# A change to a kernel

A Trainium2 kernel in raw Bass. Each change is traced through the code before it is run; then its result is given, and at the end why.

## The inputs

From the reference program:

~~~python
D_MODEL = 1024
BATCH = 1
SEQ = 1024
DEPTH = 2
DEC_BATCH = 1
DEC_SEQ = 256
PAST_LEN = 128
N_MIXERS = 2
N_CONV_LAYERS = (DEPTH + 1) // 2
N_ATTN_LAYERS = DEPTH // 2
CONV_WIDTH = 31
N_HEADS = 16
HEAD_DIM = D_MODEL // N_HEADS
N_KV_HEADS = 4
GROUP = N_HEADS // N_KV_HEADS
WINDOW = 128
BLOCK = 128
D_FF = 2752
FFN_CONV_WIDTH = 3
LN_EPS = 1e-5
NEG_BIG = -1e30
DEEPNORM_ALPHA = (2.0 * DEPTH) ** 0.25
DEEPNORM_BETA = (8.0 * DEPTH) ** -0.25
kernel_name = "hybrid_conformer_swa_convffn_encoder"
_drawn_inputs = setup_inputs
def setup_inputs(seed: int = 0) -> dict:
    key = jax.random.key(seed)
    ks = jax.random.split(key, 32)
    D, F, KVD = D_MODEL, D_FF, N_KV_HEADS * HEAD_DIM
    nA, nB = N_CONV_LAYERS, N_ATTN_LAYERS
    def nrm(k, shape, scale):
        return jax.random.normal(k, shape, jnp.float32) * scale
    def gain(k, shape):
        return 1.0 + nrm(k, shape, 0.02)
    beta = DEEPNORM_BETA
    w_k = nrm(ks[10], (nB, D, KVD), D ** -0.5)
    w_v = nrm(ks[11], (nB, D, KVD), D ** -0.5 * beta)
    return {
        "x_prompt": nrm(ks[0], (BATCH, SEQ, D), 1.0),
        "x_sample": nrm(ks[1], (DEC_BATCH, DEC_SEQ, D), 1.0),
        "conv_w_pw1": nrm(ks[2], (nA, D, 2 * D), D ** -0.5),
        "conv_b_pw1": nrm(ks[3], (nA, 2 * D), 0.02),
        "conv_w_dw": nrm(ks[4], (nA, CONV_WIDTH, D), CONV_WIDTH ** -0.5),
        "conv_b_dw": nrm(ks[5], (nA, D), 0.02),
        "conv_norm_g": gain(ks[6], (nA, D)),
        "conv_norm_b": nrm(ks[7], (nA, D), 0.02),
        "conv_w_pw2": nrm(ks[8], (nA, D, D), D ** -0.5 * beta),
        "conv_b_pw2": nrm(ks[9], (nA, D), 0.02),
        "attn_w_q": nrm(ks[12], (nB, D, N_HEADS * HEAD_DIM), D ** -0.5),
        "attn_w_kv": jnp.concatenate([w_k, w_v], axis=-1),
        "attn_w_o": nrm(ks[13], (nB, N_HEADS * HEAD_DIM, D), D ** -0.5 * beta),
        "attn_sink": nrm(ks[14], (nB, N_HEADS), 0.5),
        "ffn_w_up": nrm(ks[15], (DEPTH, D, 2 * F), D ** -0.5),
        "ffn_w_dw": nrm(ks[16], (DEPTH, FFN_CONV_WIDTH, 2 * F), FFN_CONV_WIDTH ** -0.5),
        "ffn_b_dw": nrm(ks[17], (DEPTH, 2 * F), 0.02),
        "ffn_w_down": nrm(ks[18], (DEPTH, F, D), F ** -0.5 * beta),
        "ln_mix_g": gain(ks[19], (DEPTH, D)),
        "ln_mix_b": nrm(ks[20], (DEPTH, D), 0.02),
        "ln_ffn_g": gain(ks[21], (DEPTH, D)),
        "ln_ffn_b": nrm(ks[22], (DEPTH, D), 0.02),
    }
def setup_inputs(seed=0):
    import zlib
    import numpy as np
    out = dict(_drawn_inputs(seed))
    spreads = {}
    factors = {'conv_b_pw1': 8.0,
     'conv_b_dw': 6.591,
     'conv_norm_g': 22.647,
     'conv_norm_b': 24.206,
     'conv_b_pw2': 21.607,
     'attn_sink': 8.0,
     'ffn_b_dw': 6.666}
    for name, (base, spread) in spreads.items():
        noise = np.random.default_rng([zlib.crc32(name.encode()), seed]).standard_normal(out[name].shape)
        drawn = base * np.exp(spread * noise) if base else spread * noise
        out[name] = __import__('jax').numpy.asarray(drawn.astype(out[name].dtype))
    for name, factor in factors.items():
        out[name] = (out[name] * factor).astype(out[name].dtype)
    return out
~~~

## The kernel

This version passes the check below. Parts that the changes do not touch are left out, as marked.

~~~python
from contextlib import ExitStack
import concourse.bass as bass
from concourse import mybir
F32 = mybir.dt.float32
F32R = mybir.dt.float32r
I32 = mybir.dt.int32
ALU = mybir.AluOpType
ACT = mybir.ActivationFunctionType
AX_X = mybir.AxisListType.X
P = 128
HALF = 512
RAW = 4
# ... lines 13 to 25 left out
        before = self.n
# ... lines 27 to 31 left out
def trunk(nc, w, out_prompt, out_sample, residual_dram):
    D = w["x_prompt"].shape[2]
    S0, S1 = w["x_prompt"].shape[1], w["x_sample"].shape[1]
    T = S0 + S1
    TT = T // P
    KT = D // P
    T0 = S0 // P
    TAPS = w["conv_w_dw"].shape[1]
    PAD = TAPS // 2
    NKV = 4
    NH = w["attn_sink"].shape[1]
    GROUP = NH // NKV
    HD = D // NH
    KVD = NKV * HD
    F = w["ffn_w_down"].shape[1]
    FT = F // P
    FR = F - FT * P
    DEPTH = w["ffn_w_up"].shape[0]
    NORMS = 2 * DEPTH - 1
    PE_TAPS = 9
    MORE_TAPS = 13
    ALPHA = (2.0 * DEPTH) ** 0.25
    EPS = 1e-5
    SLOPES = [2.0 ** (-8.0 * (h + 1) / NH) for h in range(NH)]
    FAR = 1.0e35
    CHUNKS = [(0, HALF), (HALF, HALF), (S0, S1)]
    assert S0 == 2 * HALF and S1 <= HALF and FR == 64 and D == 2 * HALF and HD == 64
    GROUPS = (FT - 1) // 2
    assert 2 * GROUPS + 1 == FT and GROUPS % 2 == 0
    CONV_COLS = 2 * FT + 1
    UNIT = 2
    B_PW1 = 0
    B_PW2 = B_PW1 + 2 * KT * UNIT
# ... lines 65 to 72 left out
    with ExitStack() as ctx:
        def sb(name, shape, dt=F32, where=ctx):
            return where.enter_context(nc.sbuf_tensor(name, shape, dt))
        def sem(name):
            return ctx.enter_context(nc.semaphore(name))
        XH = sb("x_hi", [P, KT, T], F32R)
        XL = sb("x_lo", [P, KT, T], F32R)
        y = sb("y", [P, TT, D])
        raw = sb("raw_pieces", [P, RAW, HALF])
        WH = sb("w_hi", [P, RING, HALF], F32R)
        WL = sb("w_lo", [P, RING, HALF], F32R)
        ident = sb("ident", [P, P])
        ffn_tab = sb("ffn_conv_table", [P, DEPTH, 4, CONV_COLS])
        conv_tab = sb("conv_table", [P, KT, TAPS])
        chan = sb("channel_table", [P, 5 + 2 * NORMS, KT])
# ... lines 88 to 93 left out
        sink = sb("sink_rows", [P, NH])
# ... lines 95 to 105 left out
        with ExitStack() as a:
            normed = sb("conv_normed", [P, TT, D], where=a)
        with ExitStack() as a:
            ffn_rows = sb("ffn_rows", [CONV_COLS, DEPTH, 4, P], where=a)
            conv_rows = sb("conv_rows", [TAPS, D], where=a)
            chan_rows = sb("chan_rows", [(5 + 2 * NORMS) * KT, P], where=a)
            dist_i = sb("distance_int", [P, 3 * P], I32, where=a)
        with ExitStack() as a:
            gain = sb("gain_rows", [P, D], where=a)
            shift = sb("shift_rows", [P, D], where=a)
            HH = sb("h_hi", [P, 2, T], F32R, where=a)
            HL = sb("h_lo", [P, 2, T], F32R, where=a)
# ... lines 118 to 120 left out
        with ExitStack() as a:
            sb("gain_below", [P, D], where=a)
            sb("shift_below", [P, D], where=a)
            pw2_bias = sb("pw2_bias_rows", [P, D], where=a)
        with ExitStack() as a:
            sb("below_first", [P, 2 * D + T], where=a)
            scaled_tile = [sb("gained_tile0", [P, KT, P], where=a)]
            sb("below_second", [P, 2 * T - D], where=a)
# ... lines 129 to 143 left out
        bank = [ctx.enter_context(nc.psum_tensor(f"bank{i}", [P, HALF], F32)) for i in range(8)]
        raw_landed = [sem(f"raw_landed{i}") for i in range(RAW)]
# ... lines 146 to 148 left out
        x_landed = [sem(f"x_landed{i}") for i in range(TT)]
        tables_landed = sem("tables_landed")
        consts_ready = sem("consts_ready")
        pool_step = sem("pool_step")
        pool_passed = sem("pool_passed")
        tab_turned = sem("tables_turned")
        tab_kept = sem("tables_kept")
# ... lines 156 to 159 left out
        turned_lo = sem("turned_lo")
# ... lines 161 to 216 left out
        av_done = sem("av_done")
        av_hi = sem("av_hi")
        av_lo = sem("av_lo")
        block = ctx.enter_context(nc.Block())
        x_rows = [w["x_prompt"][0, t * P:(t + 1) * P, :] for t in range(T0)] + \
                 [w["x_sample"][0, t * P:(t + 1) * P, :] for t in range(TT - T0)]
        out_rows = [out_prompt[0, t * P:(t + 1) * P, :] for t in range(T0)] + \
                   [out_sample[0, t * P:(t + 1) * P, :] for t in range(TT - T0)]
# ... lines 225 to 230 stand in the diff
        def landed(p):
            return 16 * sum(transfers[p % RAW:p + 1:RAW])
        @block.sync
        def _(sp):
            def slot_free(p, earlier=0):
                if p >= RAW:
                    sp.wait_ge(piece_split, earlier + p - RAW + 1)
            def column_piece(p, mat, col, half, n=4, width=P, earlier=0):
                view = mat.rearrange("(k p) f -> p k f", p=P)
                slot_free(p, earlier)
                sp.dma_start(raw[:, p % RAW, :].rearrange("p (k f) -> p k f", f=width),
                             view[:, n * half:n * (half + 1), bass.ds(col, width)]
                             ).then_inc(raw_landed[p % RAW], 16)
            def paired_piece(p, view, half):
                slot_free(p)
                for s in range(2):
                    dst = raw[:, p % RAW, :].rearrange("p (k s f) -> p k s f", k=4, s=2)
                    sp.dma_start(dst[:, :, s, :], view[:, 4 * half:4 * half + 4, s, :]
                                 ).then_inc(raw_landed[p % RAW], 16)
# ... lines 250 to 256 stand in the diff
                    c, j = p // 4, p % 4
                    sp.wait_ge(piece_split, i * 8 + p - RAW + 1)
                    view = w["conv_w_pw1"][0].rearrange("(k p) f -> p k f", p=P)
                    sp.dma_start(raw[:, p % RAW, :].rearrange("p (k f) -> p k f", f=P),
                                 view[:, 4 * (j % 2):4 * (j % 2) + 4,
                                      bass.ds(i * 2 * P + (j // 2) * D + c * P, P)]
                                 ).then_inc(raw_landed[p % RAW], 16)
            for n in range(2):
                for k in range(KT):
                    row_piece(B_PW2 + n * KT + k, w["conv_w_pw2"][0, cols(k), n * HALF:(n + 1) * HALF])
            def ffn_pieces(layer):
                up, down, base = w["ffn_w_up"][layer], w["ffn_w_down"][layer], FFN_BASE[layer]
                with sp.Fori(0, GROUPS // 2) as i:
                    for g in range(2):
                        for j in range(8):
                            f = 2 * g + j // 4
                            column_piece(base + 12 * g + j, up, i * 4 * P + f * P + (j // 2 % 2) * F,
# ... lines 274 to 279 left out
                for j in range(4):
                    column_piece(p + j, up, (FT - 1) * P + (j // 2) * F, j % 2)
                rest = up.rearrange("(k p) (s f) -> p k s f", p=P, s=2)[:, :, :, FT * P:F]
                for half in range(2):
                    paired_piece(p + 4 + half, rest, half)
                for j in range(4):
                    n = j // 2
                    if j % 2 == 0:
                        row_piece(p + 6 + j, down[(FT - 1) * P:FT * P, n * HALF:(n + 1) * HALF])
                    else:
                        row_piece(p + 6 + j, down[FT * P:F, n * HALF:(n + 1) * HALF], height=FR)
            ffn_pieces(0)
            for j in range(4):
                column_piece(B_KV + j, w["attn_w_kv"][0], (j // 2) * P, j % 2)
            for j in range(4):
                column_piece(B_KV + 4 + j, w["attn_w_kv"][0], KVD, j, n=2, width=KVD)
# ... lines 296 to 300 left out
            for n in range(2):
                for k in range(KT):
                    p = B_O + n * KT + k
                    slot_free(p)
                    for s in range(2):
                        sp.dma_start(raw[s * HD:(s + 1) * HD, p % RAW, :],
                                     o_rows[k // GROUP, s, k % GROUP, :, n * HALF:(n + 1) * HALF]
                                     ).then_inc(raw_landed[p % RAW], 16)
            ffn_pieces(1)
            for t in range(TT):
                sp.wait_ge(out_ready, t + 1)
                sp.dma_start(out_rows[t], y[:, t, :]).then_inc(out_stored, 16)
            sp.wait_ge(out_stored, 16 * TT)
# ... lines 314 to 318 left out
        SCORE_BANKS = (0, 1, 7)
        N_TABLE_DMAS = 8 * DEPTH + 6 + 2 * NORMS
        V_TAPS = TAPS - PE_TAPS
        EARLY = 4
        def more_diag(j):
            where = slice(None), j // TT, cols(j % TT)
            return XH[where], XL[where]
        FT_ALL = FT + 1
# ... lines 327 to 333 stand in the diff
            if r != 1 and t >= RES_SPLIT:
                return residual_pool, (TT - RES_SPLIT) * (r // 2) + t - RES_SPLIT + 1
            return residual_done, [0, RES_SPLIT, RES_SPLIT + TT][r] + t + 1
        SCALED_TILE = [scaled_tile, scaled_end, scaled_tile]
        TILES_TO = [(c0 + n) // P for c0, n in CHUNKS]
        GLU_COL = [PAD, PAD + HALF, PAD + S0 + PAD]
# ... lines 340 to 348 stand in the diff
            same = [b for b in range(m) if b % TT % 8 == m % TT % 8]
            return same[-1] if same else None
        BLOCKS = [(0, 4), (4, 8), (8, TT)]
        H_TILE = [min(t * P // HALF, 2) for t in range(TT)]
        def steps(text):
            out = []
            for item in text.split(","):
                what, j = item.split()
# ... lines 357 to 376 left out
        def _(pool):
            step = Count()
            pool.memset(ident[:], 0.0).then_inc(pool_step, step.one())
            pool.wait_ge(pool_step, step.now())
            pool.affine_select(out=ident[:], in_=ident[:], compare_op=ALU.not_equal, fill=1.0, base=0,
                               pattern=[[-1, P]], channel_multiplier=1).then_inc(consts_ready, 1)
            pool.memset(eps[:], EPS).then_inc(consts_ready, 1)
            def split(p, landed_value, used_value):
                pool.wait_ge(raw_landed[p % RAW], landed_value)
# ... lines 386 to 388 left out
                pool.tensor_copy(WH[:, p % RING, :], raw[:, p % RAW, :]).then_inc(piece_hi, 1)
            def split_low(p, hi_value):
                pool.wait_ge(piece_hi, hi_value)
                pool.tensor_tensor(WL[:, p % RING, :], raw[:, p % RAW, :], WH[:, p % RING, :].bitcast(F32),
# ... lines 393 to 400 left out
            pool.affine_select(out=dist[:], in_=dist[:], compare_op=ALU.is_ge, fill=FAR, base=2 * P,
                               pattern=[[-1, 3 * P]], channel_multiplier=1).then_inc(consts_ready, 1)
# ... lines 403 to 405 left out
            def stretch(first, end):
                rounds = (end - first) // RING
                per = 16 * (RING // RAW) * transfers[first]
# ... lines 409 to 424 left out
            def pool_residual(r):
                pool.wait_ge(gains_ready, r + 1)
                pool.wait_ge(turned_lo, 2 * TT * (r + 2))
# ... lines 428 to 453 left out
        def _(pe):
            owed = [False]
            def product(out, left, right, first, last, uses=0):
                mm = pe.matmul(out, left[0], right[0], start=first, stop=False)
                if owed[0]:
                    mm.then_inc(piece_used, 1)
# ... lines 460 to 466 left out
            def wblock(p, k):
                s = (p + k // 4) % RING
                c = slice((k % 4) * P, (k % 4 + 1) * P)
# ... lines 470 to 472 left out
            def turn_tile(use, t):
                before = [s for s in range(t) if TURN_BANK[use][s] == TURN_BANK[use][t]]
# ... lines 475 to 478 left out
                for half in range(2):
                    if use == 0 and before:
                        pe.wait_ge(turned_lo, 2 * before[-1] + half + 1)
                    for j in range(4):
                        mm = pe.transpose(bank[TURN_BANK[use][t] + half][:, cols(j)],
                                          y[:, t, cols(4 * half + j)], ident[:])
                    mm.then_inc(turned, 1)
            def turn_x(t):
                pe.wait_ge(x_landed[t], 16)
                turn_tile(0, t)
# ... lines 489 to 508 stand in the diff
                    pe.wait_ge(silu_ready, t - 1)
                for k in range(KT):
                    mm = pe.transpose(bank[4 + 2 * (t % 2) + k // 4][:, cols(k % 4)], normed[:, t, cols(k)],
                                      ident[:])
                mm.then_inc(cn_turned, 1)
            def pair_chunk(p, left, right, c0, n, last_chunk, between={}):
                for b, q in ((left, p), (right, p + UNIT)):
                    for k in range(KT):
                        between.get(KT * (q > p) + k, lambda: None)()
                        mm = product(bank[b][:, 0:n], wblock(q, k), xpart(k, c0, n),
                                     k == 0, k == KT - 1, uses=last_chunk and k % 4 == 3)
                return mm
            def conv_taps(c, i, first, more=0):
                pe.wait_ge(diag_ready, i * 2 + c + (2 if more else 1))
                pe.wait_ge(glu_lo_ready, i * 2 + c + 1)
                for ch, (c0, n) in enumerate(CHUNKS):
                    u = 3 * c + ch
                    if not first or u >= 2:
                        pe.wait_ge(acc_ready, i * 6 + u - 1)
                    for j in range(-more, PE_TAPS):
                        at = GLU_COL[ch] - PAD + V_TAPS + j
                        left = (diag[:, 0, j, :], diag[:, 1, j, :]) if j >= 0 else more_diag(more + j)
# ... lines 531 to 537 stand in the diff
                        s = 3 * c + ch
                        if first and c == 0:
                            pe.wait_ge(turned_lo, 2 * TILES_TO[ch])
                        if ch == 0:
                            pe.wait_ge(piece_split, i * 8 + 4 * c + 4)
                        if not first or s >= 3:
                            pe.wait_ge(glu_done, i * 6 + s - 2)
                        turns = [range(TILES_TO[0], TILES_TO[1]), range(TILES_TO[1], TT)]
# ... lines 546 to 551 stand in the diff
                        conv_taps(0, i, first)
                    elif not first:
                        conv_taps(1, i - 1, False)
            rounds(KT // 2, pw1_round)
            conv_taps(1, KT // 2 - 1, False, more=MORE_TAPS)
            pe.wait_ge(conv_done, KT)
            for t in range(TT):
                if t >= 2:
                    pe.wait_ge(ct_kept, t - 1)
                for k in range(KT):
                    mm = pe.transpose(bank[2 * (t % 2) + k // 4][:, cols(k % 4)], conv[:, k, cols(t)], ident[:])
                mm.then_inc(ct_turned, 1)
            def out_projection(base, use, between=None):
                norm = 2 * use
                turns = {(4, 4): 0, (4, 6): 1, (8, 0): 2, (8, 4): 3}
                for n in range(2):
                    for t0, t1 in BLOCKS:
                        for k in range(KT):
                            p = base + n * KT + k
                            pe.wait_ge(piece_split, p + 1)
                            for t in range(t0, t1):
# ... lines 573 to 577 left out
                                mm = product(bank[t % 8][:, :], xpart(k, t * P, P),
                                             (WH[:, p % RING, :], WL[:, p % RING, :]),
                                             k == 0, k == KT - 1, uses=(t == TT - 1))
                                if k == KT - 1:
                                    mm.then_inc(proj_done, 1)
                            if between and n == 0 and t0 == 0:
                                between(k)
# ... lines 585 to 588 left out
                        if between and n == 0 and t0 == 0:
# ... lines 590 to 594 left out
            def ffn(layer, use):
                base = FFN_BASE[layer]
                f0, d0 = ffn_before(layer)
# ... lines 598 to 600 left out
                def up_tile(p, i, s0, first):
                    for ch, (c0, n) in enumerate(CHUNKS):
                        s = s0 + ch
                        if first and s == 0:
                            pe.wait_ge(proj_kept, N_PROJ * (layer + 1))
                        if first and s == 1:
                            turn_tile(use, 7)
                        if first and s < 3:
                            pe.wait_ge(turned_lo, 2 * (TT * use + TILES_TO[ch]))
# ... lines 610 to 615 left out
                def down_bank(p, i, m, t, n, h0, rows, first):
                    if n == 0:
                        pe.wait_ge(ffn_h, f0 + h0 + H_CHUNK[t] + 1 + i * 12)
                    if not first or m >= 4:
                        pe.wait_ge(down_kept, d0 + m - 3 + i * 40)
                    for j in range(2):
                        q = p + 2 * n + j
                        r = rows[j]
                        mm = product(bank[4 + m % 4][:, :], (HH[0:r, j, cols(t)], HL[0:r, j, cols(t)]),
                                     (WH[0:r, q % RING, :], WL[0:r, q % RING, :]),
                                     j == 0, j == 1, uses=(t == TT - 1))
                    mm.then_inc(down_done, 1)
# ... lines 628 to 640 left out
                for ch, (c0, n) in enumerate(CHUNKS):
                    pe.wait_ge(ffn_raw, f0 + s + 3 + ch - 1)
                    b = 2 * ((s + 3 + ch) % 2)
                    for k in range(KT):
                        mm = product(bank[b][:, 0:n], wblock(p + 4, k), xpart(k, c0, n),
                                     k == 0, k == KT - 1, uses=(ch == 2 and k % 4 == 3))
                    mm.then_inc(ffn_up, 1)
                pe.wait_ge(piece_split, p + 10)
                def last_down(t):
                    for n in range(2):
                        down_bank(p + 6, 0, 20 * GROUPS + 2 * t + n, t, n, s + 3, (P, FR), False)
                return last_down
            unit = 0
            def take_bank():
# ... lines 655 to 658 left out
                return bank[2 + (unit - 1) % 2]
            def channel_projection(p, ch):
# ... lines 661 to 663 left out
                for k in range(KT):
                    mm = product(out[:, 0:n], wblock(p, k), xpart(k, c0, n),
                                 k == 0, k == KT - 1, uses=(ch == 2 and k % 4 == 3))
                mm.then_inc(qkv_done, 1)
            def v_projection(t):
                out = take_bank()
                pe.wait_ge(piece_split, B_KV + 8)
                for k in range(KT):
                    q, c = (B_KV + 4 + k // 2) % RING, slice((k % 2) * KVD, (k % 2 + 1) * KVD)
                    mm = product(out[:, 0:KVD], xpart(k, t * P, P), (WH[:, q, c], WL[:, q, c]),
                                 k == 0, k == KT - 1, uses=(t == TT - 1 and k % 2 == 1))
                mm.then_inc(qkv_done, 1)
            last_down = ffn(0, 1)
            split_to = 0
            for what, j in END_ORDER:
# ... lines 679 to 682 left out
                else:
                    ch = j[1] if what == "k" else H_TILE[j]
                    if ch >= split_to:
                        pe.wait_ge(turned_lo, 2 * (TT * 2 + TILES_TO[ch]))
# ... lines 687 to 694 left out
            def scores(i):
                n, rr, par = ATT[i]
                kb = key_blocks(n)
                half = slice(par * HD, (par + 1) * HD)
                for r in range(GROUP):
# ... lines 700 to 702 left out
                    pe.matmul(bank[SCORE_BANKS[u % 3]][:, 0:len(kb) * P], q_sb[half, GROUP * rr + r, cols(n)],
# ... lines 704 to 708 left out
            for i, (n, rr, par) in enumerate(ATT):
# ... lines 710 to 714 left out
                for j in range(len(kb)):
                    for r in range(GROUP):
                        mm = pe.transpose(bank[2 + j][:, cols(r)], probs[:, i % 3, r, cols(j)], ident[:])
                    mm.then_inc(probs_turned, 1)
# ... lines 719 to 723 left out
                for j, b in enumerate(kb):
                    pe.wait_ge(probs_T_kept, KEYS_TO[i] + j + 1)
                    pe.matmul(bank[5 + i % 2][0:HD, :], v_sb[:, b, g * HD:(g + 1) * HD],
                              probsT[:, (KEYS_TO[i] + j) % 2, :], start=(j == 0), stop=(j == len(kb) - 1)
                              ).then_inc(av_done, 1)
            pe.wait_ge(av_lo, len(ATT))
            out_projection(B_O, 1)
            last_down = ffn(1, 3)
            for t in range(TT):
                last_down(t)
        @block.scalar
        def _(act):
            def rounds(count, body):
# ... lines 737 to 766 stand in the diff
                    act.dma_start(rows[:], vec.to_broadcast([P, D])).then_inc(gains_landed, 16)
            def scale_gains(ln):
                act.wait_ge(gains_landed, GAINS_BY[ln])
                for rows in (gain, shift):
                    ins = act.activation(rows[:], rows[:], ACT.Copy, scale=ALPHA)
                ins.then_inc(gains_ready, 1)
            def deviation(ln, t):
                act.wait_ge(var_ready, TT * ln + t + 1)
                act.activation(std[:, t:t + 1], mv[:, t, 1:2], ACT.Sqrt, bias=eps[:, 0:1]).then_inc(std_ready, 1)
            def keep_tile(ln, t):
                for half in range(2):
                    act.wait_ge(turned, 2 * (TT * (ln + 1) + t) + half + 1)
                    if half == 0 and t >= 2:
                        act.wait_ge(turned_lo, 2 * (TT * (ln + 1) + t - 1))
                    for k in range(4 * half, 4 * half + 4):
                        ins = act.activation(SCALED_TILE[ln][t % 2][:, k, :],
                                             bank[TURN_BANK[ln + 1][t] + half][:, cols(k % 4)],
                                             ACT.Identity, scale=chan[:, 5 + 2 * ln, k:k + 1],
                                             bias=chan[:, 6 + 2 * ln, k:k + 1])
                ins.then_inc(gained, 1)
            def norm_after_projection(ln):
                for what, t in PROJ_ORDER_S:
                    {"dev": deviation, "high": keep_tile}[what](ln, t)
            def x_high(t):
                for half in range(2):
                    act.wait_ge(turned, 2 * t + half + 1)
# ... lines 793 to 799 stand in the diff
                act.sem_inc(act_passed, 1)
                for part, table in enumerate((tap_hi[:].bitcast(F32), tap_lo[:])):
                    for j in range(PE_TAPS):
                        ins = act.activation(diag[:, part, j, :], ident[:], ACT.Copy,
                                             scale=table[:, bass.ds(i * 2 + c, 1), j])
                ins.then_inc(diag_ready, 1)
            def keep_taps(c, i, first):
                for ch, (c0, n) in enumerate(CHUNKS):
                    u = 3 * c + ch
                    act.wait_ge(taps_done, i * 6 + u + 1)
                    if ch == 0 and (c == 1 or not first):
                        act.wait_ge(conv_done, i * 2 + (1 if c == 1 else -1))
                    act.sem_inc(act_passed, 1)
                    a0 = GLU_COL[ch] - PAD
                    act.activation(acc[:, c, a0:a0 + n], bank[6 + u % 2][:, 0:n], ACT.Identity,
                                   bias=chan[:, 0, bass.ds(i * 2 + c, 1)]).then_inc(acc_ready, 1)
            def pw1_round(i, first):
# ... lines 817 to 825 stand in the diff
                                       ACT.Sigmoid, bias=chan[:, 4, bass.ds(i * 2 + c, 1)]
                                       ).then_inc(sig_ready, 1)
                    if c == 1:
                        keep_taps(0, i, first)
                    elif not first:
                        keep_taps(1, i - 1, False)
                    act.wait_ge(glu_done, i * 6 + 3 * c + 3)
                    act.activation(glu_hi[:], glu[:, c, :], ACT.Copy).then_inc(glu_hi_ready, 1)
                    diagonals(c, i)
            rounds(KT // 2, pw1_round)
            for part, table in enumerate((more_hi[:].bitcast(F32), more_lo[:])):
                for j in range(MORE_TAPS):
                    ins = act.activation(more_diag(j)[part], ident[:], ACT.Copy, scale=table[:, j:j + 1])
            ins.then_inc(diag_ready, 1)
            keep_taps(1, KT // 2 - 1, False)
            for t in range(TT):
                act.wait_ge(ct_turned, t + 1)
                for half in range(2):
                    ins = act.activation(normed[:, t, half * HALF:(half + 1) * HALF],
                                         bank[2 * (t % 2) + half][:], ACT.Copy)
# ... lines 846 to 850 left out
            for t in range(TT):
# ... lines 852 to 854 left out
                for k in range(KT):
                    ins = act.activation(act_out[:, t % 2, k, :], bank[4 + 2 * (t % 2) + k // 4][:, cols(k % 4)],
                                         ACT.Silu, bias=chan[:, 2, k:k + 1], scale=chan[:, 1, k:k + 1])
                ins.then_inc(silu_ready, 1)
                act.wait_ge(silu_ready, t + 1)
                act.activation(XH[:, :, cols(t)], act_out[:, t % 2, :, :], ACT.Copy).then_inc(silu_hi, 1)
            act.dma_start(pw2_bias[:], w["conv_b_pw2"][0:1, :].to_broadcast([P, D])).then_inc(bias_landed, 16)
            for t in range(TT):
                if t == TT - 2:
                    act.wait_ge(silu_lo, TT)
                act.dma_start(y[:, t, :], x_rows[t]).then_inc(res_landed[t], 16)
# ... lines 866 to 868 left out
            def ffn(layer, use):
                f0, _ = ffn_before(layer)
                def chunk(i, s, ch, first, narrow=False):
                    n, col = CHUNKS[ch][1], RAW_COL[ch]
# ... lines 873 to 875 left out
                    for part in range(1 if narrow else 2):
                        ins = act.activation(gu_raw[:, part, col:col + n], bank[2 * (s % 2) + part][:, 0:n],
# ... lines 878 to 880 left out
                    n, rows = CONV_CHUNKS[ch][1], FR if narrow else P
# ... lines 882 to 886 left out
                if layer + 1 == DEPTH:
# ... lines 888 to 892 left out
                if layer + 1 == DEPTH:
# ... lines 894 to 900 left out
            ffn(0, 1)
            unit = 0
            def keep(out, n, scale=1.0):
                nonlocal unit
                act.wait_ge(qkv_done, unit + 1)
                act.activation(out, bank[2 + unit % 2][:, 0:n], ACT.Copy, scale=scale).then_inc(qkv_kept, 1)
# ... lines 907 to 932 left out
            for i, (n, rr, par) in enumerate(ATT):
                for j in range(len(key_blocks(n))):
# ... lines 935 to 938 left out
                    act.activation(probsT[:, u % 2, :], bank[2 + j][:, :], ACT.Copy).then_inc(probs_T_kept, 1)
                act.wait_ge(av_done, KEYS_TO[i + 1])
                act.activation(XH[par * HD:(par + 1) * HD, GROUP * rr:GROUP * (rr + 1), cols(n)],
                               bank[5 + i % 2][0:HD, :].rearrange("p (k t) -> p k t", t=P), ACT.Copy
# ... lines 943 to 955 left out
            ffn(1, 3)
        @block.vector
        def _(dve):
            vs = Count()
            def keep_split(use, t):
                whole = SCALED_TILE[use - 1][t % 2]
                dve.wait_ge(gained, TT * (use - 1) + t + 1)
                dve.tensor_copy(XH[:, :, cols(t)], whole[:]).then_inc(vec_step, vs.one())
                dve.wait_ge(vec_step, vs.now())
                dve.tensor_tensor(XL[:, :, cols(t)], whole[:], XH[:, :, cols(t)].bitcast(F32), ALU.subtract
                                  ).then_inc(turned_lo, 2)
            def norm_stats(ln, t, written):
# ... lines 968 to 973 left out
            def inverse_deviation(ln, t):
                dve.wait_ge(std_ready, TT * ln + t + 1)
                dve.reciprocal(rstd[:, t:t + 1], std[:, t:t + 1]).then_inc(vec_step, vs.one())
                dve.wait_ge(vec_step, vs.now())
                dve.wait_ge(var_ready, TT * ln + t + 1)
            def norm_apply(ln, t):
                inverse_deviation(ln, t)
# ... lines 981 to 983 left out
                dve.wait_ge(gains_ready, r + 1)
                dve.tensor_tensor(y[:, t, :], y[:, t, :], gain[:], ALU.mult).then_inc(res_step, 1)
                dve.wait_ge(res_step, RES_DONE(r, t)[1])
                dve.tensor_tensor(y[:, t, :], y[:, t, :], shift[:], ALU.add).then_inc(residual_done, 1)
            def x_low(t):
                for half in range(2):
                    k = slice(4 * half, 4 * half + 4)
                    dve.wait_ge(turned_hi, 2 * t + half + 1)
# ... lines 992 to 1006 stand in the diff
            dve.tensor_copy(tap_hi[:], conv_tab[:, :, V_TAPS:TAPS]).then_inc(tab_kept, 1)
            dve.tensor_copy(more_hi[:], more).then_inc(tab_kept, 1)
            dve.wait_ge(tab_kept, 5)
            dve.tensor_tensor(tap_lo[:], conv_tab[:, :, V_TAPS:TAPS], tap_hi[:].bitcast(F32), ALU.subtract
                              ).then_inc(tab_kept, 1)
            dve.tensor_tensor(more_lo[:], more, more_hi[:].bitcast(F32), ALU.subtract).then_inc(tab_kept, 1)
            dve.wait_ge(consts_ready, 3)
            dve.memset(glu[:], 0.0).then_inc(vec_step, vs.one())
# ... lines 1015 to 1022 stand in the diff
                                  ).then_inc(glu_lo_ready, 1)
            def conv_taps(c, i, between=lambda: None, taps=V_TAPS):
                tap = lambda k: conv_tab[:, bass.ds(i * 2 + c, 1), k]
                dve.wait_ge(acc_ready, i * 6 + 3 * c + 3)
                for k in range(taps):
                    last = k == taps - 1
                    for c0, n, a0 in ((0, S0, 0), (S0, S1, S0 + PAD)):
                        if k > 0:
                            dve.wait_ge(vec_step, vs.now() - (0 if last and c0 else 1))
                        ins = dve.scalar_tensor_tensor(
                            out=conv[:, bass.ds(i * 2 + c, 1), c0:c0 + n] if last else acc[:, c, a0:a0 + n],
                            in0=glu[:, c, a0 + k:a0 + k + n], scalar=tap(k), in1=acc[:, c, a0:a0 + n],
# ... lines 1035 to 1037 left out
                    if k == 3:
                        between()
                ins.then_inc(conv_done, 1)
            def conv_round(i, first):
                for c in range(2):
                    if not first:
                        dve.wait_ge(conv_done, i * 2 + c - 1)
                    for ch, (c0, n) in enumerate(CHUNKS):
                        s = 3 * c + ch
                        dve.wait_ge(sig_ready, i * 6 + s + 1)
                        dve.scalar_tensor_tensor(
                            out=glu[:, c, GLU_COL[ch]:GLU_COL[ch] + n], in0=bank[2 * ch][:, 0:n],
                            scalar=chan[:, 3, bass.ds(i * 2 + c, 1)],
# ... lines 1051 to 1059 left out
            conv_taps(1, KT // 2 - 1, taps=V_TAPS - MORE_TAPS)
# ... lines 1061 to 1073 left out
            def silu_low(t):
                dve.wait_ge(silu_hi, t + 1)
                dve.tensor_tensor(XL[:, :, cols(t)], act_out[:, t % 2, :, :], XH[:, :, cols(t)].bitcast(F32),
# ... lines 1077 to 1092 left out
            def out_projection(use, ln):
                def add(n, t):
                    m, half = n * TT + t, slice(n * HALF, (n + 1) * HALF)
                    dve.wait_ge(proj_done, N_PROJ * use + m + 1)
                    dve.tensor_tensor(y[:, t, half], y[:, t, half], bank[t % 8][:], ALU.add
# ... lines 1098 to 1110 left out
                for what, t in PROJ_ORDER_V:
                    if what == "add":
                        add(1, t)
                    elif what == "stats":
                        norm_stats(ln, t, (proj_kept, N_PROJ * use + TT + t + 1))
                    elif what == "norm":
                        norm_apply(ln, t)
                    else:
                        keep_split(ln + 1, t)
            def ffn(layer, use):
                f0, d0 = ffn_before(layer)
                dve.wait_ge(turned_lo, 2 * TT * (use + 1))
                for col in (0, 1 + S0, 1 + S0 + 1 + S1):
                    dve.memset(gu_raw[:, :, col:col + 1], 0.0).then_inc(vec_step, vs.one())
                dve.wait_ge(vec_step, vs.now())
                def conv3(out, part, ch, col, last_sem, rows=P):
                    _, n, a0 = CONV_CHUNKS[ch]
                    tab = lambda tap: ffn_tab[:, layer, tap, col]
                    dve.tensor_scalar(out[:, 0:n], gu_raw[:, part, a0:a0 + n], tab(0), tab(3), ALU.mult,
                                      ALU.add).then_inc(vec_step, vs.one())
                    for tap in (1, 2):
                        dve.wait_ge(vec_step, vs.now())
                        ins = dve.scalar_tensor_tensor(
                            out=out[:, 0:n], in0=gu_raw[:, part, a0 + tap:a0 + tap + n], scalar=tab(tap),
                            in1=out[:, 0:n], op0=ALU.mult, op1=ALU.add)
                        if tap == 1:
# ... lines 1137 to 1149 left out
                def chunk(i, s, ch, slot, f, group_done, between=lambda: None):
                    dve.wait_ge(ffn_raw, f0 + s + 1 + i * 12)
                    conv3(g_conv, 0, ch, bass.ds(i * 4 + f, 1), ffn_gc)
                    conv3(u_conv, 1, ch, bass.ds(i * 4 + FT + f, 1), ffn_conv)
                    between()
# ... lines 1155 to 1157 left out
                def add_down(i, m, t, n):
                    dve.wait_ge(down_done, d0 + m + 1 + i * 40)
                    half = slice(n * HALF, (n + 1) * HALF)
                    dve.tensor_tensor(y[:, t, half], y[:, t, half], bank[4 + m % 4][:], ALU.add
                                      ).then_inc(down_kept, 1)
                def two_groups(i, first):
                    for g in range(2):
# ... lines 1165 to 1167 left out
                        for f in range(2):
                            for ch in range(3):
                                done = None if first and g == 0 else d0 + 20 * g + i * 40
# ... lines 1171 to 1183 left out
                for ch in range(3):
                    chunk(0, s + ch, ch, 0, FT - 1, d0 + 20 * GROUPS)
                for ch in range(3):
                    n = CONV_CHUNKS[ch][1]
                    dve.wait_ge(ffn_raw, f0 + s + 3 + ch + 1)
                    conv3(g_conv, 0, ch, slice(2 * FT, 2 * FT + 1), ffn_conv)
                    dve.wait_ge(ffn_conv, f0 + s + 3 + ch + 1)
                    dve.tensor_copy(u_conv[0:FR, 0:n], g_conv[FR:P, 0:n]).then_inc(ffn_gc, 1)
                    dve.wait_ge(ffn_gc, f0 + s + 3 + ch + 1)
                    split_hidden(0, s + 3 + ch, ch, 1, FR)
# ... lines 1194 to 1196 left out
                if layer + 1 < DEPTH:
                    for what, t in END_ORDER_V:
                        if what == "add":
                            last_add(t)
                        elif what == "stats":
                            norm_stats(use, t, (down_kept, d0 + 20 * GROUPS + 2 * t + 2))
# ... lines 1203 to 1206 left out
                else:
                    for t in range(TT + 2):
                        if t < TT:
                            last_add(t)
                            norm_stats(use, t, (down_kept, d0 + 20 * GROUPS + 2 * t + 2))
# ... lines 1212 to 1222 left out
            ffn(0, 1)
            dve.wait_ge(tables_landed, 16 * N_TABLE_DMAS)
            dve.wait_ge(consts_ready, 3)
# ... lines 1226 to 1228 left out
            def biased_scores(i):
                n, rr, par = ATT[i]
                kb = key_blocks(n)
                nk, d0, b = len(kb) * P, (kb[0] - n + 1) * P, i % 3
# ... lines 1233 to 1235 left out
                for r in range(GROUP):
                    u = GROUP * i + r
                    dve.wait_ge(score_done, u + 1)
                    dve.scalar_tensor_tensor(out=probs[:, b, r, 0:nk], in0=dist[:, d0:d0 + nk],
                                             scalar=-SLOPES[h0 + r], in1=bank[SCORE_BANKS[u % 3]][:, 0:nk],
# ... lines 1241 to 1244 left out
                dve.tensor_tensor(nmax[:, b, :], nmax[:, b, :], sink[:, h0:h0 + GROUP], ALU.max
# ... lines 1246 to 1249 left out
                dve.tensor_tensor(sexp[:, b, :], nmax[:, b, :], sink[:, h0:h0 + GROUP], ALU.add
# ... lines 1251 to 1265 left out
            def heads_low(i):
                n, rr, par = ATT[i]
                dve.wait_ge(av_hi, i + 1)
                where = slice(par * HD, (par + 1) * HD), slice(GROUP * rr, GROUP * (rr + 1)), cols(n)
                dve.tensor_tensor(XL[where], bank[5 + i % 2][0:HD, :].rearrange("p (k t) -> p k t", t=P),
# ... lines 1271 to 1283 left out
            ffn(1, 3)
_INS = ["x_prompt", "x_sample", "conv_w_pw1", "conv_b_pw1", "conv_w_dw", "conv_b_dw", "conv_norm_g",
        "conv_norm_b", "conv_w_pw2", "conv_b_pw2", "attn_w_q", "attn_w_kv", "attn_w_o", "attn_sink",
        "ffn_w_up", "ffn_w_dw", "ffn_b_dw", "ffn_w_down", "ln_mix_g", "ln_mix_b", "ln_ffn_g", "ln_ffn_b"]
# ... lines 1288 to 1307 left out
~~~

## The check

Each version is built for the chip and then run in the instruction-level simulator with its race detector on. The run must end, and the outputs must be finite and agree with the reference within bounds. A version can fail by a data race, a semaphore race, a deadlock, NaN or inf, wrong values, a read of memory that it has not written, or a refusal by the build. The simulator fills memory that was never written with NaN and refuses most reads of bytes that still belong to an earlier tile. The race detector takes semaphore waits and drains, with what follows from them, as order. Queue order serves between TensorE's matmuls and transposes, except in the row-tile case below; on another engine it does not order a compute instruction's write after an earlier compute instruction's read, whatever the distance. It also counts as data races, when nothing orders them, two engines on one PSUM bank and 32-partition quadrant, reads included; two matmuls from different row tiles of one tiling mode into one bank and quadrant; and two Pool instructions in which different Q7 cores both read or both write the same 16 partitions, the cores being counted from each operand's start partition. A wait on an engine's compute instruction covers its earlier compute instructions. Most reads of SBUF or PSUM bytes last written under another tensor's name are refused, padding included.

## Change 1, to the kernel above

~~~diff
--- before.py
+++ after.py
@@ -225,6 +225,9 @@
         residual_rows = [residual_dram[t * P:(t + 1) * P, :] for t in range(TT)]
         def cols(t):
             return slice(t * P, (t + 1) * P)
+        def norm_vectors(ln):
+            which, layer = ("mix", "ffn")[ln % 2], ln // 2
+            return w[f"ln_{which}_g"][layer:layer + 1, :], w[f"ln_{which}_b"][layer:layer + 1, :]
         transfers = [1] * N_PIECES
         for p in [*range(B_Q, B_FFN1), *(b + 12 * GROUPS + 4 + h for b in FFN_BASE for h in range(2))]:
             transfers[p] = 2
@@ -250,7 +253,30 @@
             def row_piece(p, rows, earlier=0, height=P):
                 slot_free(p, earlier)
                 sp.dma_start(raw[0:height, p % RAW, :], rows).then_inc(raw_landed[p % RAW], 16)
-            for p in range(8):
+            for p in range(RAW):
+                column_piece(B_PW1 + p, w["conv_w_pw1"][0], (p // 2 % 2) * D + (p // 4) * P, p % 2)
+            for layer in range(DEPTH):
+                for first_row, col in ((0, 0), (FT, F)):
+                    for taps, src in ((slice(0, 3), w["ffn_w_dw"][layer]), (slice(3, 4), w["ffn_b_dw"][layer:layer + 1])):
+                        sp.dma_start(ffn_rows[first_row:first_row + FT, layer, taps, :],
+                                      src[:, col:col + FT * P].rearrange("t (f p) -> f t p", p=P)
+                                      ).then_inc(tables_landed, 16)
+                        d0 = 0 if col == 0 else FR
+                        sp.dma_start(ffn_rows[2 * FT:2 * FT + 1, layer, taps, d0:d0 + FR],
+                                      src[:, col + FT * P:col + F].rearrange("t (f p) -> f t p", p=FR)
+                                      ).then_inc(tables_landed, 16)
+            sp.dma_start(conv_rows[:], w["conv_w_dw"][0]).then_inc(tables_landed, 16)
+            for row, name, n in ((0, "conv_b_dw", 1), (1, "conv_norm_g", 1), (2, "conv_norm_b", 1),
+                                 (3, "conv_b_pw1", 2)):
+                sp.dma_start(chan_rows[row * KT:(row + n) * KT, :],
+                              w[name].rearrange("a (k p) -> (a k) p", p=P)).then_inc(tables_landed, 16)
+            for ln in range(NORMS):
+                for j, vec in enumerate(norm_vectors(ln)):
+                    row = 5 + 2 * ln + j
+                    sp.dma_start(chan_rows[row * KT:(row + 1) * KT, :],
+                                  vec.rearrange("a (k p) -> (a k) p", p=P)).then_inc(tables_landed, 16)
+            sp.dma_start(sink[:], w["attn_sink"][0:1, :].to_broadcast([P, NH])).then_inc(tables_landed, 16)
+            for p in range(RAW, 8):
                 column_piece(B_PW1 + p, w["conv_w_pw1"][0], (p // 2 % 2) * D + (p // 4) * P, p % 2)
             with sp.Fori(1, KT // 2) as i:
                 for p in range(8):
@@ -327,7 +353,7 @@
         N_DOWN = 20 * (GROUPS + 1)
         N_PROJ = 2 * TT
         GAINS_BY = [32, 64, 96, 128]
-        TURN_BANK = [[4, 6] * (TT // 2), [0, 2, 2, 4, 6] + [4, 6, 4, 6, 4], [0] * TT,
+        TURN_BANK = [[4, 6, 4, 6, 4, 6, 4, 6, 4, 4], [0, 2, 2, 4, 6] + [4, 6, 4, 6, 4], [0] * TT,
                      [0, 2, 2, 4, 6] + [4, 6, 4, 6, 4]]
         RES_SPLIT = TT // 2
         def RES_DONE(r, t):
@@ -340,9 +366,6 @@
         H_CHUNK = [0 if (t + 1) * P < HALF else 1 if t < T0 else 2 for t in range(TT)]
         CONV_CHUNKS = [(0, HALF - 1, 0), (HALF - 1, HALF + 1, HALF - 1), (S0, S1, S0 + 1)]
         RAW_COL = [1, 1 + HALF, 1 + S0 + 1]
-        def norm_vectors(ln):
-            which, layer = ("mix", "ffn")[ln % 2], ln // 2
-            return w[f"ln_{which}_g"][layer:layer + 1, :], w[f"ln_{which}_b"][layer:layer + 1, :]
         def ffn_before(layer):
             return 3 * FT_ALL * layer, N_DOWN * layer
         def bank_before(m):
@@ -489,20 +512,23 @@
             pe.wait_ge(consts_ready, 2)
             for t in range(TILES_TO[0]):
                 turn_x(t)
-            pe.wait_ge(consts_ready, 3)
-            pe.wait_ge(tables_landed, 16 * N_TABLE_DMAS)
-            for layer in range(DEPTH):
-                for tap in range(4):
-                    o = (4 * layer + tap) * CONV_COLS
-                    mm = pe.transpose(bank[0][:, o:o + CONV_COLS], ffn_rows[:, layer, tap, :],
-                                      ident[0:CONV_COLS, 0:CONV_COLS])
-            mm.then_inc(tab_turned, 1)
-            for k in range(KT):
-                mm = pe.transpose(bank[1][:, k * TAPS:(k + 1) * TAPS], conv_rows[:, cols(k)],
-                                  ident[0:TAPS, 0:TAPS])
-            mm.then_inc(tab_turned, 1)
-            n = (5 + 2 * NORMS) * KT
-            pe.transpose(bank[2][:, 0:n], chan_rows[:, :], ident[0:n, 0:n]).then_inc(tab_turned, 1)
+            def turn_tables():
+                pe.wait_ge(consts_ready, 3)
+                pe.wait_ge(tables_landed, 16 * N_TABLE_DMAS)
+                pe.wait_ge(turned_lo, 2 * TILES_TO[1])
+                for layer in range(DEPTH):
+                    for tap in range(4):
+                        o = (4 * layer + tap) * CONV_COLS
+                        mm = pe.transpose(bank[6][:, o:o + CONV_COLS], ffn_rows[:, layer, tap, :],
+                                          ident[0:CONV_COLS, 0:CONV_COLS])
+                mm.then_inc(tab_turned, 1)
+                for k in range(KT):
+                    mm = pe.transpose(bank[7][:, k * TAPS:(k + 1) * TAPS], conv_rows[:, cols(k)],
+                                      ident[0:TAPS, 0:TAPS])
+                mm.then_inc(tab_turned, 1)
+                n = (5 + 2 * NORMS) * KT
+                pe.transpose(bank[7][:, KT * TAPS:KT * TAPS + n], chan_rows[:, :], ident[0:n, 0:n]
+                             ).then_inc(tab_turned, 1)
             def back_tile(t):
                 pe.wait_ge(cn_ready, t + 1)
                 if t >= 2:
@@ -531,7 +557,6 @@
                         mm = product(bank[6 + u % 2][:, 0:n], left, (glu_hi[:, at:at + n], glu_lo[:, at:at + n]),
                                      j == -more, j == PE_TAPS - 1)
                     mm.then_inc(taps_done, 1)
-            pe.wait_ge(tab_kept, 3)
             def pw1_round(i, first):
                 for c in range(2):
                     for ch, (c0, n) in enumerate(CHUNKS):
@@ -546,6 +571,8 @@
                         between = {}
                         if first and c == 0 and ch < 2:
                             between = {4 * (t % 4) + 2: (lambda t=t: turn_x(t)) for t in turns[ch]}
+                            if ch == 1:
+                                between[12] = turn_tables
                         pair_chunk(B_PW1 + 4 * c, 2 * ch, 2 * ch + 1, c0, n, ch == 2, between
                                    ).then_inc(pw1_done, 1)
                     if c == 1:
@@ -737,30 +764,7 @@
                 body(0, True)
                 with act.Fori(1, count) as i:
                     body(i, False)
-            for t in range(TILES_TO[0]):
-                act.dma_start(y[:, t, :], x_rows[t]).then_inc(x_landed[t], 16)
-            for layer in range(DEPTH):
-                for first_row, col in ((0, 0), (FT, F)):
-                    for taps, src in ((slice(0, 3), w["ffn_w_dw"][layer]), (slice(3, 4), w["ffn_b_dw"][layer:layer + 1])):
-                        act.dma_start(ffn_rows[first_row:first_row + FT, layer, taps, :],
-                                      src[:, col:col + FT * P].rearrange("t (f p) -> f t p", p=P)
-                                      ).then_inc(tables_landed, 16)
-                        d0 = 0 if col == 0 else FR
-                        act.dma_start(ffn_rows[2 * FT:2 * FT + 1, layer, taps, d0:d0 + FR],
-                                      src[:, col + FT * P:col + F].rearrange("t (f p) -> f t p", p=FR)
-                                      ).then_inc(tables_landed, 16)
-            act.dma_start(conv_rows[:], w["conv_w_dw"][0]).then_inc(tables_landed, 16)
-            for row, name, n in ((0, "conv_b_dw", 1), (1, "conv_norm_g", 1), (2, "conv_norm_b", 1),
-                                 (3, "conv_b_pw1", 2)):
-                act.dma_start(chan_rows[row * KT:(row + n) * KT, :],
-                              w[name].rearrange("a (k p) -> (a k) p", p=P)).then_inc(tables_landed, 16)
-            for ln in range(NORMS):
-                for j, vec in enumerate(norm_vectors(ln)):
-                    row = 5 + 2 * ln + j
-                    act.dma_start(chan_rows[row * KT:(row + 1) * KT, :],
-                                  vec.rearrange("a (k p) -> (a k) p", p=P)).then_inc(tables_landed, 16)
-            act.dma_start(sink[:], w["attn_sink"][0:1, :].to_broadcast([P, NH])).then_inc(tables_landed, 16)
-            for t in range(TILES_TO[0], TT):
+            for t in range(TT):
                 act.dma_start(y[:, t, :], x_rows[t]).then_inc(x_landed[t], 16)
             def load_gains(ln):
                 for rows, vec in zip((gain, shift), norm_vectors(ln)):
@@ -793,7 +797,7 @@
                     act.activation(XH[:, 4 * half:4 * half + 4, cols(t)],
                                    bank[TURN_BANK[0][t] + half][:].rearrange("p (k t) -> p k t", t=P), ACT.Copy
                                    ).then_inc(turned_hi, 1)
-            for t in range(TILES_TO[1]):
+            for t in range(TT):
                 x_high(t)
             act.wait_ge(tab_kept, 7)
             def diagonals(c, i):
@@ -817,9 +821,6 @@
                 for c in range(2):
                     for ch, (c0, n) in enumerate(CHUNKS):
                         s = 3 * c + ch
-                        if first and s == 1:
-                            for t in range(TILES_TO[1], TT):
-                                x_high(t)
                         act.wait_ge(pw1_done, i * 6 + s + 1)
                         act.sem_inc(act_passed, 1)
                         act.activation(conv[:, bass.ds(i * 2 + c, 1), c0:c0 + n], bank[2 * ch + 1][:, 0:n],
@@ -992,15 +993,14 @@
                     dve.tensor_tensor(XL[:, k, cols(t)],
                                       bank[TURN_BANK[0][t] + half][:].rearrange("p (k t) -> p k t", t=P),
                                       XH[:, k, cols(t)].bitcast(F32), ALU.subtract).then_inc(turned_lo, 1)
-            for t in range(TILES_TO[0]):
+            for t in range(TT):
                 x_low(t)
             dve.wait_ge(tab_turned, 1)
-            dve.tensor_copy(ffn_tab[:].rearrange("p l t c -> p (l t c)"), bank[0][:, 0:4 * DEPTH * CONV_COLS]
+            dve.tensor_copy(ffn_tab[:].rearrange("p l t c -> p (l t c)"), bank[6][:, 0:4 * DEPTH * CONV_COLS]
                             ).then_inc(tab_kept, 1)
-            dve.wait_ge(tab_turned, 2)
-            dve.tensor_copy(conv_tab[:].rearrange("p k t -> p (k t)"), bank[1][:, 0:KT * TAPS]).then_inc(tab_kept, 1)
             dve.wait_ge(tab_turned, 3)
-            dve.tensor_copy(chan[:].rearrange("p v k -> p (v k)"), bank[2][:, 0:(5 + 2 * NORMS) * KT]
+            dve.tensor_copy(conv_tab[:].rearrange("p k t -> p (k t)"), bank[7][:, 0:KT * TAPS]).then_inc(tab_kept, 1)
+            dve.tensor_copy(chan[:].rearrange("p v k -> p (v k)"), bank[7][:, KT * TAPS:(TAPS + 5 + 2 * NORMS) * KT]
                             ).then_inc(tab_kept, 1)
             dve.wait_ge(tab_kept, 3)
             more = conv_tab[:, KT - 1, V_TAPS - MORE_TAPS:V_TAPS]
@@ -1015,8 +1015,6 @@
             dve.memset(acc[:], 0.0).then_inc(vec_step, vs.one())
             dve.wait_ge(vec_step, vs.now())
             dve.wait_ge(tab_kept, 5)
-            for t in range(TILES_TO[0], TT):
-                x_low(t)
             def glu_low(c, i):
                 dve.wait_ge(glu_hi_ready, i * 2 + c + 1)
                 dve.tensor_tensor(glu_lo[:], glu[:, c, :], glu_hi[:].bitcast(F32), ALU.subtract
~~~

### Trace

1. The hunks, in order.
 - `norm_vectors` moves above the blocks.
 - SP now issues pieces 0..3, then the table DMAs (`ffn_rows`, `conv_rows`, `chan_rows`, `sink`; semaphore `tables_landed`), then pieces 4..7.
 - `TURN_BANK[0]` changes: tile 9 goes to banks 4 and 5.
 - The old place of `norm_vectors` is dropped.
 - PE: the table transposes become `turn_tables`, with a wait on `turned_lo`, in banks 6 and 7 in place of 0, 1, 2.
 - PE: `pe.wait_ge(tab_kept, 3)` is removed.
 - PE: `between[12] = turn_tables` is added in chunk 1 of round 0.
 - ACT: its table DMAs leave, and all ten x loads come together.
 - ACT: `x_high` runs for all ten tiles before `tab_kept` 7, and its later loop is removed.
 - DVE: `x_low` runs for all ten first, the table copies read banks 6 and 7, and the later `x_low` loop is removed.

2. Sizes: T = 1280, TT = 10, KT = 8, TILES_TO = [4, 8, 10], FT = 21, FR = 64, CONV_COLS = 43, NORMS = 3, TAPS = 31.

3. Names. Does the SP block use anything not yet defined? Block bodies run where they are decorated. `DEPTH`, `FT`, `F`, `FR`, `KT`, `NORMS` and `NH` are set at the top, and `norm_vectors` now stands before `@block.sync`. `N_TABLE_DMAS` is not used there. No name is missing.

4. DMA count. Per layer there are 2 × 2 × 2 = 8, so 16; `conv_rows` 1; four channel vectors; 6 norm vectors; `sink` 1. The total is 28, and `8 * DEPTH + 6 + 2 * NORMS` = 28. Both printed waits ask for 16 × 28, the full sum, so no partial count is relied on when completions mix, which the Trainium skill's DMA page requires. These are plain fp32 copies, which SP may issue. Row 42 of `ffn_rows` gets columns 0..63 from col 0 and 64..127 from col F, so it is wholly written.

5. SP progress. Pieces 0..3 need no slot wait. The tables have no wait. Piece 4 waits for `piece_split` 1, which Pool gives from `raw_landed` of piece 0. PE's unit 0 asks for `piece_split` 4, which is pieces 0..3. Nothing there needs the tables. Pool's order around `consts_ready` 3 is left out, but the old PE also waited for 3 before it consumed any piece, so that value cannot depend on PE's weight use.

6. PE, first chunk. `turn_x` for tiles 0..3 uses banks 4, 6, 4, 6 (with 5 and 7). Tile 2 waits for `turned_lo` 1 and 2, tile 3 for 3 and 4. Chunk 0 waits for `turned_lo` 8, then writes banks 0 and 1, calling tiles 4..7 at keys 2, 6, 10, 14. Does the removed `tab_kept` 3 wait expose banks 0..2? It guarded DVE's table reads there; those reads now go to 6 and 7, and no other engine has touched 0..3 by then.

7. PE, chunk 1. It waits for `turned_lo` 16, writes banks 2 and 3, and calls tile 8 at key 2 and tile 9 at key 6. Tile 8 is in 4 and 5: its predecessor is tile 6, so the waits are 13 and 14. Tile 9 is also in 4 and 5: `before[-1]` is 8, so the waits are 17 and 18, half by half. ACT runs `x_high(8)` with no table wait and DVE runs `x_low(8)` before any `tab_turned` wait, so both values arrive. In the old order DVE stopped for the tables before tile 4; moving every `x_low` ahead is what makes the late tables possible.

8. `turn_tables` at key 12 (range 0..15, so it is called). Are banks 6 and 7 free? Their last tenant is tile 7, whose last `x_low` gives `turned_lo` 16. That read itself waits for ACT's `turned_hi`, so both readers are covered. Tiles 8 and 9 do not touch 6 or 7, which is the purpose of the new last entry 4. With the old [4, 6] pattern tile 9 would have been there.

9. Extents. Bank 6 holds 8 × 43 = 344 columns. Bank 7 holds 248 + 88 = 336. All are below 512. DVE's chan slice is 248 to (31 + 11) × 8 = 336, matching the 88 columns written.

10. Collisions. DVE reads bank 6 after `tab_turned` 1 while PE may write bank 7: another bank. DVE reads bank 7 only after `tab_turned` 3, when both of its transposes have ended; had it kept the wait for 2, it would have met the chan transpose in the same bank. The wait for 3 covers the earlier ones, as PE matmuls complete in program order.

11. Two transposes of different height in bank 7: 31 rows, then 88, both from partition 0. Are they different row tiles of one mode? Both start at row 0; a 31-row operand and an 88-row one do not sit at two row positions of one tiling mode, so queue order between TensorE instructions stands. These transposes accumulate nothing, and `first_mm` clears bits and not data, by the Trainium skill's PSUM page, so the conv columns survive. The eight transposes into one bank for `ffn_tab` show the same pattern within one height.

12. The interrupted pair. At key 12 bank 3 holds an open accumulation of the right unit. The table transposes go to banks 6 and 7 and leave its bits alone. `owed` is attached to the next `product`, so the transposes do not disturb `piece_used`.

13. Circular wait? ACT blocks at `tab_kept` 7 until DVE copies, and DVE blocks at `tab_turned`. PE reaches `turn_tables` needing only `turned_lo` 16 and 18, pieces, constants and DMAs. `glu_done` is asked for only from s = 3. The old in-round `x_high` at s = 1 is gone, and tiles 8 and 9 have run ahead of the table wait. Chunk 2 waits for `turned_lo` 20, all of which DVE gives before stopping for tables. Its banks 4 and 5 are then free of tile 9. The chain has no cycle.

14. Later use of 6 and 7: `conv_taps` waits for `diag_ready`, which ACT raises only after `tab_kept` 7, hence after DVE's copies at counts 1, 2, 3. The order is kept without the removed wait.

15. Overlaid rows. `ffn_rows`, `conv_rows` and `chan_rows` share space with `normed`, gains and other scopes, and now live longer. `normed` is written after the rounds. ACT's printed writes to `conv` and `diag` and DVE's memsets all follow the table waits. Some scopes and the call sites of `load_gains` are left out; nothing printed writes there before the turn.

16. Values. `chan`, `conv_tab` and `ffn_tab` get the same data. `tab_kept` still counts 1..7: three copies, two highs, two lows. `vec_step` counts are untouched by the moved `x_low` calls.

17. Weighing: no fault was found. The riskiest access is the table transposes into banks 6 and 7 in mid-round; `pe.wait_ge(turned_lo, 2 * TILES_TO[1])` closes it before, `dve.wait_ge(tab_turned, 3)` closes it at the read, and `diag_ready` after. The remaining doubt is the pair of unequal heights in bank 7 and the omitted lines. The forecast is a pass.

Verdict before the run: it passes the check (chance of passing: 87 in 100).

### Result

The version passed the check.

## Why change 1 passed

A near version failed with a data race:

~~~text
PsumBankConflict: PSUM bank conflict (core 0): DVE READ(bank7) and the earlier PE WRITE(bank7) both use PSUM bank 7, partitions 0-31, and nothing orders them: the earlier instruction is PE instruction #181 and engine DVE is only synchronized with PE instructions through #180.
Prior Instruction I-1943 :  PE Matmult out=[dt.float32@bank7_set+248:[[512, 128], [1, 88]]] in=[dt.float32@ident_set:[[128, 88], [1, 88]], dt.float32@chan_rows_set:[[128, 88], [1, 128]]] start_tensor_calc=True stop_tensor_calc=True is_transpose=True tile_size=(128, 128) tile_position=(0, 0)  update:S[tables_turned]++1
[cut]
~~~

From that version to this one:

~~~diff
--- before.py
+++ after.py
@@ -999,7 +999,6 @@
             dve.tensor_copy(ffn_tab[:].rearrange("p l t c -> p (l t c)"), bank[6][:, 0:4 * DEPTH * CONV_COLS]
                             ).then_inc(tab_kept, 1)
-            dve.wait_ge(tab_turned, 2)
+            dve.wait_ge(tab_turned, 3)
             dve.tensor_copy(conv_tab[:].rearrange("p k t -> p (k t)"), bank[7][:, 0:KT * TAPS]).then_inc(tab_kept, 1)
-            dve.wait_ge(tab_turned, 3)
             dve.tensor_copy(chan[:].rearrange("p v k -> p (v k)"), bank[7][:, KT * TAPS:(TAPS + 5 + 2 * NORMS) * KT]
                             ).then_inc(tab_kept, 1)
~~~

The riskiest place is bank 7, which now holds two tables: the eight `conv_rows` transposes in columns 0..247, and the `chan_rows` transpose in 248..335. `tab_turned` reaches 2 after the first group and 3 after the second. `dve.wait_ge(tab_turned, 3)` before the `conv_tab` copy holds DVE until PE has finished both.

The near version waited for 2 there and for 3 only before the `chan` copy. Its message names a DVE read of bank 7 against PE #181, with output `bank7_set+248`, 88 columns and `chan_rows_set` as operand. DVE was synchronized only through #180, likely the last `conv_rows` transpose. The read is likely the `conv_tab` copy, which is the one behind the wait for 2. The columns are disjoint, but the rule goes by bank and 32-partition quadrant, as the message and the PSUM page both state. In the kernel before the change the wait for 2 was enough, because the tables stood apart in `bank[1]` and `bank[2]`.

Before the write, tile 7 is the last tenant of banks 6 and 7. `pe.wait_ge(turned_lo, 2 * TILES_TO[1])` asks for 16, which covers its reads; chunk 1 has already waited for 16.

The trace in hindsight. Step 10 decided it: a kept wait for 2 "would have met the chan transpose in the same bank", which is the pair the near run's message points to. Recounted: 28 table DMAs, 344 columns in bank 6, 336 in bank 7, `turned_lo` 16 for tile 7 and 17 and 18 for tile 9's turn. Step 5 (how Pool raises `piece_split`) and step 15 (the overlaid rows) rested partly on left-out lines. The pass settles, for the checker, step 11's doubt about transposes of 31 and 88 rows sharing bank 7, and step 15's doubt about the tables' longer life; neither is shown on a chip.

To carry over. When transposes that had separate PSUM banks are packed into one, check that the first read of that bank waits for the last write into it, or that each later write waits for the reads before it, since disjoint columns do not separate two engines within one bank and quadrant.
